# Mixer projections: new order of the double pairs, a variable drain rate for the side-work queue, and a later start for the first head's preparation

A Trainium2 kernel in Tile, reviewed for correctness before it was run.

## The reference

~~~python
import math
import jax, jax.numpy as jnp
from jax import lax
import numpy as np
D_MODEL = 1024
BATCH = 1
SEQ = 1024
DEPTH = 1
CHUNK = 64
Q_BLOCK = 128
CONV_WIDTH = D_MODEL // 2
CONV_K = 3
DA_HEADS = 4
DA_HEAD_DIM = 64
DA_V_DIM = 2 * DA_HEAD_DIM
DA_QK_WIDTH = 2 * DA_HEADS * DA_HEAD_DIM
DA_V_WIDTH = DA_HEADS * DA_V_DIM
D_FF = 2816
ROPE_THETA = 10000.0
NORM_EPS = 1e-6
LAMBDA_STD = 0.1
IN_SPLITS = [CONV_WIDTH, CONV_WIDTH, CONV_WIDTH, DA_QK_WIDTH, DA_QK_WIDTH, DA_V_WIDTH, D_MODEL, D_MODEL]
IN_WIDTH = sum(IN_SPLITS)
kernel_name = "hybrid_conv_diffattn_macaron_block"
def rms_norm(x, g):
    xf = x.astype(jnp.float32)
    y = xf * lax.rsqrt(jnp.mean(xf * xf, axis=-1, keepdims=True) + NORM_EPS)
    return (y * g.astype(jnp.float32)).astype(x.dtype)
def swiglu(x, w_gate, w_up, w_down):
    return (jax.nn.silu(x @ w_gate) * (x @ w_up)) @ w_down
def rope_tables(seq, dim):
    inv_freq = 1.0 / (ROPE_THETA ** (jnp.arange(0, dim, 2, dtype=jnp.float32) / dim))
    ang = jnp.arange(seq, dtype=jnp.float32)[:, None] * inv_freq[None, :]
    return jnp.cos(ang)[:, None, :], jnp.sin(ang)[:, None, :]
def apply_rope(x, cos, sin):
    xf = x.astype(jnp.float32)
    x1, x2 = jnp.split(xf, 2, axis=-1)
    out = jnp.concatenate([x1 * cos - x2 * sin, x2 * cos + x1 * sin], axis=-1)
    return out.astype(x.dtype)
def short_gated_conv(xc, b_gate, c_gate, conv_w):
    z = c_gate * xc
    rhs = conv_w[:, None, :].astype(z.dtype)
    zc = lax.conv_general_dilated(z, rhs, window_strides=(1,), padding=[(CONV_K - 1, 0)],
                                  dimension_numbers=('NWC', 'WIO', 'NWC'),
                                  feature_group_count=z.shape[-1])
    return b_gate * zc
def diff_attention(q, k, v, lam):
    bsz, seq = q.shape[0], q.shape[1]
    nb = seq // Q_BLOCK
    scale = 1.0 / math.sqrt(DA_HEAD_DIM)
    k_chunk = jnp.arange(seq) // CHUNK
    qb = q.reshape(bsz, nb, Q_BLOCK, 2 * DA_HEADS, DA_HEAD_DIM).transpose(1, 0, 2, 3, 4)
    def block(args):
        q_blk, blk_idx = args
        s = jnp.einsum('bqhd,bkhd->bhqk', q_blk, k).astype(jnp.float32) * scale
        q_chunk = (blk_idx * Q_BLOCK + jnp.arange(Q_BLOCK)) // CHUNK
        mask = k_chunk[None, :] <= q_chunk[:, None]
        s = jnp.where(mask[None, None], s, -jnp.inf)
        p = jax.nn.softmax(s, axis=-1).reshape(bsz, DA_HEADS, 2, Q_BLOCK, seq)
        a = p[:, :, 0] - lam * p[:, :, 1]
        return jnp.einsum('bhqk,bkhe->bqhe', a.astype(v.dtype), v)
    o = lax.map(block, (qb, jnp.arange(nb)))
    return o.transpose(1, 0, 2, 3, 4).reshape(bsz, seq, DA_HEADS, DA_V_DIM)
def setup_inputs(seed: int = 0) -> dict:
    key = jax.random.key(seed)
    ks = jax.random.split(key, 24)
    f32 = jnp.float32
    def w(k, shape, fan_in):
        return jax.random.normal(k, shape, f32) * (fan_in ** -0.5)
    def gain(k, shape):
        return 1.0 + 0.02 * jax.random.normal(k, shape, f32)
    L = DEPTH
    return {
        "x": jax.random.normal(ks[0], (BATCH, SEQ, D_MODEL), f32),
        "norm_ffn1": gain(ks[1], (L, D_MODEL)),
        "ffn1_gate": w(ks[2], (L, D_MODEL, D_FF), D_MODEL),
        "ffn1_up": w(ks[3], (L, D_MODEL, D_FF), D_MODEL),
        "ffn1_down": w(ks[4], (L, D_FF, D_MODEL), D_FF),
        "norm_mix": gain(ks[5], (L, D_MODEL)),
        "w_in": w(ks[6], (L, D_MODEL, IN_WIDTH), D_MODEL),
        "b_gate": 0.01 * jax.random.normal(ks[7], (L, 2 * D_MODEL), f32),
        "conv_w": w(ks[8], (L, CONV_K, CONV_WIDTH), CONV_K),
        "w_conv_out": w(ks[9], (L, CONV_WIDTH, D_MODEL), CONV_WIDTH),
        "lambda_q1": LAMBDA_STD * jax.random.normal(ks[10], (L, DA_HEAD_DIM), f32),
        "lambda_k1": LAMBDA_STD * jax.random.normal(ks[11], (L, DA_HEAD_DIM), f32),
        "lambda_q2": LAMBDA_STD * jax.random.normal(ks[12], (L, DA_HEAD_DIM), f32),
        "lambda_k2": LAMBDA_STD * jax.random.normal(ks[13], (L, DA_HEAD_DIM), f32),
        "subln_g": gain(ks[14], (L, DA_V_DIM)),
        "w_attn_out": w(ks[15], (L, DA_V_WIDTH, D_MODEL), DA_V_WIDTH),
        "w_o": w(ks[16], (L, D_MODEL, D_MODEL), D_MODEL),
        "norm_ffn2": gain(ks[17], (L, D_MODEL)),
        "ffn2_gate": w(ks[18], (L, D_MODEL, D_FF), D_MODEL),
        "ffn2_up": w(ks[19], (L, D_MODEL, D_FF), D_MODEL),
        "ffn2_down": w(ks[20], (L, D_FF, D_MODEL), D_FF),
        "norm_final": gain(ks[21], (D_MODEL,)),
    }
def reference(x, norm_ffn1, ffn1_gate, ffn1_up, ffn1_down, norm_mix, w_in, b_gate, conv_w,
              w_conv_out, lambda_q1, lambda_k1, lambda_q2, lambda_k2, subln_g, w_attn_out, w_o,
              norm_ffn2, ffn2_gate, ffn2_up, ffn2_down, norm_final):
    bsz, seq, _ = x.shape
    cos, sin = rope_tables(seq, DA_HEAD_DIM)
    split_pts = list(np.cumsum(IN_SPLITS)[:-1])
    h = x
    for l in range(DEPTH):
        h = h + 0.5 * swiglu(rms_norm(h, norm_ffn1[l]), ffn1_gate[l], ffn1_up[l], ffn1_down[l])
        u = rms_norm(h, norm_mix[l])
        proj = u @ w_in[l]
        xc, bg, cg, q, k, v, g_conv, g_attn = jnp.split(proj, split_pts, axis=-1)
        y_conv = short_gated_conv(xc, bg, cg, conv_w[l]) @ w_conv_out[l]
        q = apply_rope(q.reshape(bsz, seq, 2 * DA_HEADS, DA_HEAD_DIM), cos, sin)
        k = apply_rope(k.reshape(bsz, seq, 2 * DA_HEADS, DA_HEAD_DIM), cos, sin)
        v = v.reshape(bsz, seq, DA_HEADS, DA_V_DIM)
        lambda_init = 0.8 - 0.6 * math.exp(-0.3 * l)
        lam = (jnp.exp(jnp.sum(lambda_q1[l].astype(jnp.float32) * lambda_k1[l].astype(jnp.float32)))
               - jnp.exp(jnp.sum(lambda_q2[l].astype(jnp.float32) * lambda_k2[l].astype(jnp.float32)))
               + lambda_init)
        o = diff_attention(q, k, v, lam)
        o = rms_norm(o, subln_g[l]) * (1.0 - lambda_init)
        y_attn = o.reshape(bsz, seq, DA_V_WIDTH) @ w_attn_out[l]
        g_conv = jax.nn.sigmoid(g_conv + b_gate[l, :D_MODEL])
        g_attn = jax.nn.sigmoid(g_attn + b_gate[l, D_MODEL:])
        h = h + (g_conv * y_conv + g_attn * y_attn) @ w_o[l]
        h = h + 0.5 * swiglu(rms_norm(h, norm_ffn2[l]), ffn2_gate[l], ffn2_up[l], ffn2_down[l])
    return rms_norm(h, norm_final)
_drawn_inputs = setup_inputs
def setup_inputs(seed=0):
    import zlib
    import numpy as np
    out = dict(_drawn_inputs(seed))
    spreads = {}
    factors = {'norm_ffn1': 4.77,
     'b_gate': 26.346,
     'lambda_q1': 200.0,
     'subln_g': 41.768,
     'norm_ffn2': 21.657,
     'norm_final': 20.915,
     'lambda_q2': 43.28,
     'lambda_k2': 8.0}
    for name, (base, spread) in spreads.items():
        noise = np.random.default_rng([zlib.crc32(name.encode()), seed]).standard_normal(out[name].shape)
        drawn = base * np.exp(spread * noise) if base else spread * noise
        out[name] = __import__('jax').numpy.asarray(drawn.astype(out[name].dtype))
    for name, factor in factors.items():
        out[name] = (out[name] * factor).astype(out[name].dtype)
    return out
~~~

## The kernel before

This version deadlocked:

~~~text
DeadlockException: Deadlock detected!
Tile Q_783_6629 (needed by I-6630, InstDMACopy from kernel.py::206) is waiting for a slot of tag 'Q' of pool 'sb' (bufs=19); all of that tag's slots are held by Q_535_4472, Q_536_4473, Q_538_4494, Q_539_4495, Q_591_4941, Q_592_4942, Q_596_4988, Q_597_4989, Q_626_5280, Q_627_5281, Q_632_5329, Q_633_5330, Q_638_5378, Q_639_5379, Q_641_5415, Q_740_6294, Q_747_6336, Q_772_6578, Q_776_6586.
If the tiles on a line above must be live at the same time, raise bufs= for their tag or give some of them another tag.
  line 1208, in kernel: with tile.TileContext(nc, schedule_with_timeline_sim=True) as tc:
~~~

Parts that the change does not touch are left out, as marked.

~~~python
import math
from collections import deque
from contextlib import ExitStack
import numpy as np
import concourse.bass as bass
import concourse.tile as tile
from concourse import mybir
from concourse._compat import with_exitstack
from concourse.masks import make_identity
F32 = mybir.dt.float32
F32R = mybir.dt.float32r
AF = mybir.ActivationFunctionType
ALU = mybir.AluOpType
AX = mybir.AxisListType
P = 128
SEQ = 1024
TH = 512
D = 1024
DFF = 2816
NFP = DFF // 256
NWP = 20
EPS = 1e-6
HEADS = 4
LAM_INIT = 0.8 - 0.6 * math.exp(-0.3 * 0)
NEG_BIG = -1.5e38
C_G1, C_GM, C_G2, C_GF = 0, 8, 16, 24
C_BG = 32
C_CW = 48
C_SUB = 60
C_N = 61
ORDER = (2, 1, 7, 6, 4, 5, 3)
A_STEPS = {7: (((0, 0), (0, 0), (1, 0), -1),), 6: (((0, 0), (1, 1), (0, 0), -1),), 5: (((1, 0), (1, 0), (1, 1), 1),)}
A_POST = {6: (((0, 1), (0, 1), (0, 0), -1),)}
A_USE = {1: (0, 0), 2: (0, 1), 3: (0, 1), 4: (1, 1), 5: (1, 0), 6: (0, 0), 7: (0, 0)}
B_STEPS = {7: (((0, 1), (1, 1), (0, 1), -1),), 6: (((0, 0), (0, 1), (0, 0), 1),),
           4: (((1, 0), (1, 0), (0, 0), -1),), 5: (((0, 0), (1, 1), (0, 0), -1),)}
B_USE = {1: (0, 0), 2: (1, 0), 3: (1, 1), 4: (1, 0), 5: (0, 0), 6: (0, 0), 7: (0, 1), 9: (0, 1)}
CHAIN = {2: "z", 1: "x", 7: "w", 6: "x", 4: "w", 5: "x", 3: "x"}
HEADS_OF = (2, 1, 7)
TAKES = {2: (0, 0), 1: (0, 0), 7: (1, 1), 6: (1, 0), 4: (1, 0), 5: (1, 1), 3: (0, 1)}
LAST = {(0, 0): 1, (1, 0): 4, (1, 1): 5, (0, 1): 3}
A_FIRST = {2: (0, 1), 1: (0, 0), 7: (1, 0), 6: (1, 1)}
C_FIRST = {2: (0, 0), 7: (1, 1), 6: (1, 0), 3: (0, 1)}
PLAIN = {(0, 0): 1, (1, 0): 2, (0, 1): 9, (1, 1): 3}
class Operands:
# ... lines 46 to 49 left out
    def plan(self, i):
        if i in self.left or i in self.made:
            return
        self.left[i] = deque()
# ... lines 54 to 73 left out
        while l:
            l.popleft()()
        return self.made[i]
class Blocks(Operands):
    def __init__(self, k, nk):
        super().__init__(k)
        self.nk = nk
        self.q = [[None, None], [None, None]]
    def pieces(self, i):
        return self.nk
    def tiles(self, i):
        k = self.k
        hi, lo = self.made[i] = (k.t("Q", [P, self.nk, TH], F32R), k.t("Q", [P, self.nk, TH], F32R))
        def one(c):
            for dst, a, b, sign in B_STEPS.get(i, ()):
                d, a, b = (self.q[x][t][:, c, :] for x, t in (dst, a, b))
                k.tt(d, a, b, ALU.add if sign > 0 else ALU.subtract)
            x, t = B_USE[i]
            k.split(self.q[x][t][:, c, :], hi[:, c], lo[:, c], key="b")
        return [lambda c=c: one(c) for c in range(self.nk)]
class Stream(Operands):
    def __init__(self, k, src, chunks):
        super().__init__(k)
        self.src, self.chunks = src, chunks
        self.raw = {}
    def load(self, x):
        i, c = x
        j0, j1 = self.chunks[c]
        r = self.raw[x] = self.k.t("Q", [P, j1 - j0, TH], F32R)
        self.k.nc.sync.dma_start(r.bitcast(F32), self.src[i][:, j0:j1, :])
    def spans(self, x):
        j0, j1 = self.chunks[x[1]]
        return [slice(a, min(a + 2, j1 - j0)) for a in range(0, j1 - j0, 2)]
    def pieces(self, x):
        return len(self.spans(x))
    def tiles(self, x):
        k = self.k
        lo = self.raw.pop(x)
        hi = k.t("Q", list(lo.shape), F32R)
        self.made[x] = hi, lo
        return [lambda s=s: k.split(lo[:, s].bitcast(F32), hi[:, s], lo[:, s], key="b") for s in self.spans(x)]
class K:
    BUFS = {"Q": 19, "A": 4, "F": 4, "C": 10}
    AHEAD = 4
    BG = 4
    HP = 400
    def __init__(self, ctx, tc, io):
        self.tc = tc
        self.nc = tc.nc
        self.io = io
        self.n = 0
        ep = lambda **kw: ctx.enter_context(tc.tile_pool(**kw))
        self.sb = ep(name="sb", bufs=1)
        self.psum = ep(name="psum", bufs=1, space=bass.MemoryType.PSUM)
        self.dram = ep(name="dram", bufs=1, space=bass.MemoryType.DRAM)
        self.acc = {}
        self.queue = deque()
        self.bg = deque()
        self.slow = deque()
        self.rot = self.na = 0
        self.halves = deque()
        self.fixed = False
    def t(self, tag, shape, dtype=F32, bufs=None):
        self.n += 1
        return self.sb.tile(shape, dtype, tag=tag, name=f"{tag}_{self.n}", bufs=bufs or self.BUFS.get(tag, 1))
    def C(self, dtype=F32):
        return self.t("C", [P, TH], dtype)
    PS_BUFS = {"ps": 1, "sc": 2, "ot": 1, "at": 2}
    def ps(self, tag="ps"):
        self.n += 1
        w = SEQ if tag == "sc" else TH
        return self.psum.tile([P, w], F32, tag=tag, name=f"{tag}_{self.n}", bufs=self.PS_BUFS[tag])
    def psd(self):
        kind = ("sc", "at", "sc", "ps", "half", "ot", "half", "at")[self.rot % 8]
        self.rot += 1
        if kind == "half":
            return self.halves.popleft()
        r = self.ps(kind)
        if kind == "sc":
            self.halves.append(r[:, TH:])
            return r[:, :TH]
        return r
    def dt(self, name, shape):
        return self.dram.tile(shape, F32, tag=name, name=name)
    def submit(self, prep, run):
        self.queue.append((run, prep()))
        if len(self.queue) > self.AHEAD:
            self.step()
    def step(self):
        run, a = self.queue.popleft()
        run(a)
    def flush(self):
        while self.queue:
            self.step()
        self.rot, self.halves = 0, deque()
    def aside(self, n=1):
        for _ in range(min(len(self.slow), n)):
            self.slow.popleft()()
    def background(self, n=None):
        for _ in range(min(len(self.bg), n or self.BG)):
            self.bg.popleft()()
    def share(self, key, frac):
        a = self.acc.get(key, 0.0) + frac
        hit = a >= 1.0 - 1e-9
        self.acc[key] = a - 1.0 if hit else a
        return hit
    def tt(self, out, a, b, op, pool=0.0, key="tt"):
        e = self.nc.gpsimd if self.share(key, pool) else self.nc.vector
        e.tensor_tensor(out, a, b, op)
    def split(self, src, hi, lo, hi_act=1.0, lo_pool=0.0, key="s"):
        if self.share(key + "h", hi_act):
            self.nc.scalar.copy(hi, src)
        else:
            self.nc.vector.tensor_copy(hi, src)
        self.tt(lo, src, hi.bitcast(F32), ALU.subtract, lo_pool, key + "l")
    def a_sums(self, steps, get):
        for dst, a, b, sign in steps:
            self.tt(get(*dst), get(*a), get(*b), ALU.add if sign > 0 else ALU.subtract)
    def make_a(self, i, get, nk):
        self.na += 1
        o = self.t("AF"[self.na % 2], [P, 2, nk, P], F32R)
        self.split(get(*A_USE[i]), o[:, 0], o[:, 1], key="a")
        return o
    def mm3(self, ps, a, b, nk, first=True):
        hi, lo = b
        mm = lambda *x, **kw: self.nc.tensor.matmul(*x, skip_group_check=True, **kw)
        for k in range(nk):
            mm(ps, a[:, 0, k], hi[:, k], start=first and k == 0, stop=False)
            mm(ps, a[:, 0, k], lo[:, k], start=False, stop=False)
            mm(ps, a[:, 1, k], hi[:, k], start=False, stop=k == nk - 1)
    def load_raw(self, src):
        r = self.t("Q", [P, 2, 8, P])
        self.nc.sync.dma_start(r, src)
        return r
    def pair_jobs(self, raw, B, done, single=None):
        nc = self.nc
        C, bank = {}, {}
        def job(n, i):
            def prep():
                get = lambda o, k: raw[:, o, 4 * k : 4 * k + 4, :]
                self.a_sums(A_STEPS.get(i, ()), get)
                a = self.make_a(i, get, 4)
                self.a_sums(A_POST.get(i, ()), get)
                return a
            def run(a):
                b = B.get(i)
                if i in HEADS_OF:
                    bank[CHAIN[i]] = self.psd()
                ps = bank[CHAIN[i]]
                self.mm3(ps, a, b, 4, i in HEADS_OF)
                if n + 1 < len(ORDER):
                    B.plan(ORDER[n + 1])
                self.background()
                o, t = TAKES[i]
                if (o, t) not in C and LAST[o, t] == i and single is not None:
                    single(o, t, ps)
                    return
                if (o, t) not in C:
                    C[o, t] = self.C()
                    nc.scalar.copy(C[o, t], ps)
                else:
                    nc.vector.tensor_tensor(C[o, t], C[o, t], ps, ALU.add)
                if LAST[o, t] == i:
                    done(o, t, C[o, t])
                self.aside()
            return prep, run
        return [job(n, i) for n, i in enumerate(ORDER)]
    def plain_jobs(self, raws, B, dones):
        made, acc = {}, {}
        def job(x, o, t, n, kk):
            def prep():
                if t == 0:
                    self.na += 1
                    a = made[x, o, kk] = self.t("AF"[self.na % 2], [P, 2, 4, P], F32R)
                    self.split(raws[x][:, o, 4 * kk : 4 * kk + 4, :], a[:, 0], a[:, 1], key="pa")
                return made[x, o, kk]
            def run(a):
                hi, lo = B.get(PLAIN[kk, t])
                if n == 0:
                    acc[x, o, t] = self.psd()
                ps = acc[x, o, t]
                mm = self.nc.tensor.matmul
                for q in range(4):
                    mm(ps, a[:, 0, q], hi[:, q], start=n == q == 0, stop=False)
                    mm(ps, a[:, 0, q], lo[:, q], start=False, stop=False)
                    mm(ps, a[:, 1, q], hi[:, q], start=False, stop=n == 1 and q == 3)
                self.background()
                if n == 1:
                    c = self.C()
                    self.nc.scalar.copy(c, ps)
                    dones[x](o, t, c)
            return prep, run
        return [job(x, o, t, n, kk) for t in range(2) for n, kk in enumerate((t, 1 - t)) for x in range(len(raws)) for o in range(2)]
    def two(self, a, b):
        return [x for ab in zip(a, b) for x in ab]
    def res(self, nks, W, B, key, h, scale, done, ahead=None, pre=None):
        nc = self.nc
        bank = {}
        steps = [(i, c) for i in ORDER for c in range(len(nks))]
        end = len(nks) - 1
        def job(m, i, c, j):
            nk = nks[c]
            get = lambda o, k: W(o, k, c)[:, :nk, j * P : (j + 1) * P]
            both = lambda o, k: W(o, k, c)[:, :nk, j * P : (j + 2) * P]
            def prep():
                if m == 0 and j == 0:
                    B.get(key(i, c))
                if j == 0 and m + 1 < len(steps):
                    B.plan(key(*steps[m + 1]))
                if j % 2 == 0:
# ... lines 284 to 288 left out
            def run(a):
# ... lines 290 to 309 left out
                if LAST[o, t] == i != 1:
                    done(o, t, j)
                if m == len(steps) - 1 and j == 3:
                    self.fixed, self.rot, self.halves = False, 0, deque()
            return prep, run
        for m, (i, c) in enumerate(steps):
            if ahead is not None:
                for x in range(2) if m == 0 else (1,):
                    if m + x < len(steps):
                        ahead(*steps[m + x])
            if (i, c) == (5, end) and pre is not None:
# ... lines 321 to 363 left out
    def ffn_in(self, raws, B, wg, wu, gd, j0=0):
        nc = self.nc
        for j in range(j0, NFP):
            rg, ru = raws
            G = {}
# ... lines 369 to 401 left out
    CH = ((0, 3), (3, 7), (7, 11))
    def ffn_out(self, hsrc, gd, wd, done, pre=None):
        nc = self.nc
        h = done.h = [[None, None], [None, None]]
        B = Stream(self, gd, self.CH)
        W = {}
# ... lines 408 to 464 left out
class Start:
# ... lines 466 to 489 left out
    WARM = 20
# ... lines 491 to 542 left out
    def run(self, load):
        k = self.k
        XO = [(0, 0), (0, 1), (1, 0), (1, 1)]
        B = self.B.get
# ... lines 547 to 609 left out
class Mixer:
# ... lines 611 to 618 left out
        self.bd = [[d(f"bd{a}{t}", [P, 2, TH]) for t in range(2)] for a in range(2)]
    def constants(self):
        k, nc = self.k, self.k.nc
        self.ident = k.t("ident", [P, P])
        make_identity(nc, self.ident)
        mm = k.C()
        nc.gpsimd.memset(mm[:, 0:192], 0.0)
        nc.gpsimd.memset(mm[0:1, 0:64], 1.0)
        nc.gpsimd.memset(mm[0:1, 128:192], NEG_BIG)
        self.mask = k.t("msk", [P, 192], F32R)
        nc.vector.tensor_copy(self.mask, mm[:, 0:192])
        lam = k.C()
        lv = k.C()[:, 0:256]
        nc.sync.dma_start(lv, k.io["lambdas"])
        nc.vector.tensor_tensor(lam[:, 0:64], lv[:, 0:64], lv[:, 64:128], ALU.mult)
        nc.vector.tensor_tensor(lam[:, 64:128], lv[:, 128:192], lv[:, 192:256], ALU.mult)
        ls = k.t("lams", [P, 4])
        nc.vector.tensor_reduce(ls[:, 0:2], lam[:, 0:128].rearrange("p (a b) -> p a b", b=64), AX.X, ALU.add)
        nc.scalar.activation(ls[:, 2:4], ls[:, 0:2], AF.Exp)
        self.nlam = k.t("nlam", [P, 1])
        nc.vector.tensor_tensor(self.nlam, ls[:, 3:4], ls[:, 2:3], ALU.subtract)
        nc.vector.tensor_scalar(self.nlam, self.nlam, LAM_INIT, None, ALU.subtract)
        self.gsub = k.t("gsub", [P, 1])
        nc.vector.tensor_scalar(self.gsub, k.cst[:, C_SUB : C_SUB + 1], -(1.0 - LAM_INIT), None, ALU.mult)
    def rope_done(self, which, p):
        k, nc = self.k, self.k.nc
        X = {}
        def done(o, t, c):
            X[o, t] = c
            if (1 - o, t) not in X:
                return
            x1, x2 = X[0, t], X[1, t]
            cos, sin = self.cs[:, 0, t * TH : (t + 1) * TH], self.cs[:, 1, t * TH : (t + 1) * TH]
            b, d = k.C(), k.C()
            tt = k.tt
            dst = self.qk[which, p]
            def products():
                tt(b, x2, sin, ALU.mult)
                tt(d, x1, sin, ALU.mult)
                tt(x1, x1, cos, ALU.mult)
            def sums():
                tt(x2, x2, cos, ALU.mult)
                tt(x1, x1, b, ALU.subtract)
                tt(x2, x2, d, ALU.add)
                for hh, x in ((0, x1), (1, x2)):
                    for c4 in range(4):
                        nc.sync.dma_start(dst[c4, 32 * hh : 32 * hh + 32, t * TH : (t + 1) * TH], x[32 * c4 : 32 * c4 + 32, :])
            k.slow.extend((products, sums))
        return done
    def v_done(self, p):
        def done(o, t, c):
            self.k.nc.sync.dma_start(self.vd[2 * p + o][:, t * TH : (t + 1) * TH], c)
        return done
    def conv_done(self, j):
        k, nc = self.k, self.k.nc
        X, Z = {}, {}
        def done(o, t, c):
            X[o, t] = c
            if (1 - o, t) not in X:
                return
            z = Z[t] = k.t("C", [P, TH + 2])
            k.tt(z[:, 2:], X[1, t], X[0, t], ALU.mult)
            if len(Z) < 2:
                return
            nc.gpsimd.memset(Z[0][:, 0:2], 0.0)
            nc.vector.tensor_copy(Z[1][:, 0:2], Z[0][:, TH:])
            w = lambda a: k.cst[:, C_CW + 3 * j + a : C_CW + 3 * j + a + 1]
            def half(th):
                zc, z, b = X[0, th], Z[th], k.C()
                nc.sync.dma_start(b, self.bd[j // 2][th][:, j % 2])
                nc.scalar.mul(zc, z[:, 2:], w(2))
                nc.vector.scalar_tensor_tensor(zc, z[:, 1 : TH + 1], w(1), zc, ALU.mult, ALU.add)
                nc.vector.scalar_tensor_tensor(zc, z[:, 0:TH], w(0), zc, ALU.mult, ALU.add)
                def gated():
                    k.tt(zc, zc, b, ALU.mult)
                    nc.sync.dma_start(self.yd[j // 2][th][:, j % 2], zc)
                k.slow.appendleft(gated)
            k.slow.extend((lambda: half(0), lambda: half(1)))
        return done
    def bg_done(self, jp):
        k, nc = self.k, self.k.nc
        def done(o, t, c):
            nc.sync.dma_start(self.bd[jp][t][:, o, :], c)
        return done
    def gate_bias(self, w, j, o):
        c = C_BG + 8 * w + j + 4 * o
        return self.k.cst[:, c : c + 1]
    def gate_done(self, w, j):
        k, nc = self.k, self.k.nc
        def done(o, t, c):
            if w == 0:
                nc.scalar.activation(c, c, AF.Sigmoid, bias=self.gate_bias(w, j, o))
            nc.sync.dma_start(self.gd[w][j][:, 2 * o + t, :], c)
        return done
    PAIRS = ([("g", 0, j) for j in range(4)]
             + [("b", 0), ("k", 0), ("v", 0), ("q", 0), ("b", 1), ("k", 1), ("v", 1), ("q", 1)]
             + [("c", j) for j in range(4)]
             + [("g", 1, j) for j in range(4)])
    def loads(self):
        k = self.k
        return [k.load_raw(k.io["w_in"][0]), k.load_raw(k.io["w_in"][1])]
    def done(self, idx):
        pr = self.PAIRS[idx]
        return {"k": lambda: self.rope_done("k", pr[1]), "q": lambda: self.rope_done("q", pr[1]),
                "v": lambda: self.v_done(pr[1]), "c": lambda: self.conv_done(pr[1]),
                "b": lambda: self.bg_done(pr[1]), "g": lambda: self.gate_done(pr[1], pr[2])}[pr[0]]()
    def head(self, h):
        k, nc = self.k, self.k.nc
        p, c0 = h // 2, 2 * (h % 2)
        kst = k.t("Q", [P, 2, SEQ], F32R)
        v = k.t("Q", [P, 2, 8, P], F32R)
        self.kv[h] = (kst, v)
        for s in range(2):
            kds = []
            for a in range(2):
                kd = k.C()
                for r in range(2):
                    nc.sync.dma_start(kd[64 * r : 64 * r + 64, :], self.qk["k", p][c0 + s][:, a * TH : (a + 1) * TH])
                kds.append(kd)
            yield
            for a, kd in enumerate(kds):
                ks = kst[:, s, a * TH : (a + 1) * TH]
                nc.scalar.copy(ks, kd)
                nc.gpsimd.tensor_tensor(ks[64:128], kd[64:128], ks[64:128].bitcast(F32), ALU.subtract)
                yield
        vraws = []
        for a in range(2):
            vraws.append(k.C())
            nc.sync.dma_start(vraws[a], self.vd[h][:, a * TH : (a + 1) * TH])
        yield
        for a, vraw in enumerate(vraws):
            tp = k.ps("at") if h else k.psd()
            for b in range(4):
                nc.tensor.transpose(tp[:, b * P : (b + 1) * P], vraw[:, b * P : (b + 1) * P], self.ident)
            src = tp.rearrange("p (b n) -> p b n", n=P)
            k.split(src, v[:, 0, 4 * a : 4 * a + 4], v[:, 1, 4 * a : 4 * a + 4], 1.0, 0.0, "v")
            yield
    def load_q(self, h, qp):
        k, nc = self.k, self.k.nc
        p, c0 = h // 2, 2 * (h % 2)
        qraw = k.t("C", [P, 2, 256])
        for r in range(2):
            nc.sync.dma_start(qraw[64 * r : 64 * r + 64], self.qk["q", p][c0 : c0 + 2, :, qp * 256 : (qp + 1) * 256].rearrange("s f n -> f s n"))
        qs = self.qs[h, qp] = k.t("A", [P, 2, 2, 256], F32R)
        yield
        nc.scalar.copy(qs[:, 0], qraw)
        nc.gpsimd.tensor_tensor(qs[:, 1], qraw, qs[:, 0].bitcast(F32), ALU.subtract)
    def score(self, h, qp, qb, s):
        k, nc = self.k, self.k.nc
        qs, kst = self.qs[h, qp], self.kv[h][0]
        n = (2 * qp + qb + 1) * P
        sc = k.ps("sc")
        for a in range(0, n, TH):
            w = min(TH, n - a)
            for hl in range(2):
                nc.tensor.matmul(sc[:, a : a + w], qs[:, hl, s, qb * P : (qb + 1) * P], kst[:, s, a : a + w],
                                 start=hl == 0, stop=hl == 1 and a + w < n)
        nc.tensor.matmul(sc[:, n - 64 : n], self.mask[:, 0:128], self.mask[:, 128:192], start=False, stop=True)
        self.sc[h, qp, qb, s] = sc[:, :n]
    def peak(self, h, qp, qb, s):
        k, nc = self.k, self.k.nc
        sc = self.sc[h, qp, qb, s]
        if s == 0:
            self.e[h, qp, qb] = k.t("Q", [P, 2, SEQ]), k.t("sm", [P, 8], bufs=4)
        sm = self.e[h, qp, qb][1]
        nc.vector.tensor_reduce(sm[:, s : s + 1], sc, AX.X, ALU.max)
    def expo(self, h, qp, qb, s):
        k, nc = self.k, self.k.nc
        sc = self.sc.pop((h, qp, qb, s))
        e, sm = self.e[h, qp, qb]
        nc.scalar.mul(sm[:, 2 + s : 3 + s], sm[:, s : s + 1], -0.125)
        nc.scalar.activation(e[:, s, : sc.shape[1]], sc, AF.Exp, bias=sm[:, 2 + s : 3 + s], scale=0.125, accum_out=sm[:, 4 + s : 5 + s])
    def scaled(self, h, qp, qb):
        k, nc = self.k, self.k.nc
        e, sm = self.e[h, qp, qb]
        n = (2 * qp + qb + 1) * P
        nc.vector.reciprocal(sm[:, 6:7], sm[:, 4:5])
        nc.gpsimd.tensor_scalar(e[:, 0, :n], e[:, 0, :n], sm[:, 6:7], 1.0, ALU.mult, ALU.mult)
    def combine(self, h, qp, qb):
        k, nc = self.k, self.k.nc
        e, sm = self.e[h, qp, qb]
        n = (2 * qp + qb + 1) * P
        nc.vector.reciprocal(sm[:, 7:8], sm[:, 5:6])
        nc.vector.tensor_tensor(sm[:, 7:8], sm[:, 7:8], self.nlam, ALU.mult)
        nc.vector.scalar_tensor_tensor(e[:, 0, :n], e[:, 1, :n], sm[:, 7:8], e[:, 0, :n], ALU.mult, ALU.add)
    def turn(self, h, qp, i):
        k, nc = self.k, self.k.nc
        if i > qp:
            return
        tp = k.ps("at").rearrange("p (b q n) -> p b q n", b=2, q=2)
        for b in range(2):
            for qb in range(2):
# ... lines 811 to 851 left out
    def attend(self, fill, late):
# ... lines 853 to 860 left out
        last = None
        for n in range(len(units) + 2):
            u = units[n] if n < len(units) else None
            p = units[n - 1] if 0 < n <= len(units) else None
            on = lambda f, x, *a: f(*x, *a) if x is not None else None
            ql = self.load_q(*units[n + 1]) if n + 1 < len(units) else empty
            if n % 4 == 1 and n // 4 + 1 < HEADS:
                nxt = self.head(n // 4 + 1)
# ... lines 869 to 922 left out
    def plain(self, idxs, f):
        k, nc = self.k, self.k.nc
        H = {(0, 0): f.B.get(1), (1, 0): f.B.get(2), (1, 1): f.B.get(3)}
# ... lines 926 to 945 left out
        for n, (i, o) in enumerate(todo):
            a = ws
            _, w, j = self.PAIRS[i]
            for t in range(2):
# ... lines 950 to 952 left out
                for kk in range(2) if t == 0 else (1, 0):
                    hi, lo = H[kk, t]
                    for q in range(4):
                        for x, y in ((0, hi), (0, lo), (1, hi)):
                            nc.tensor.matmul(ps, a[kk][:, x, q], y[:, q], start=c == 0, stop=c == 23)
                            c += 1
                        if c == 24:
                            def ready(ps=ps, o=o, t=t, w=w, j=j):
                                g = k.C()
                                nc.scalar.copy(g, ps)
                                nc.sync.dma_start(self.gd[w][j][:, 2 * o + t, :], g)
                            self.ready = ready
                        if q % 2:
                            yield
                if t == 0 and n + 1 < len(todo):
                    ws = weights(*todo[n + 1])
                if t == 1 and o == 0 and i + 1 in idxs:
                    raw[i + 1] = k.load_raw(k.io["w_in"][i + 1])
        self.settle()
    def split_y(self, src):
        k = self.k
        r = k.t("Q", [P, 2, 2, TH], F32R)
        for j in range(2):
            k.split(src[:, j], r[:, 0, j], r[:, 1, j], 0.7, 0.4, "y")
        return r
    def merge(self, w, yq, wsrc, m):
        k, nc = self.k, self.k.nc
        def weights(n, j, o):
            raw = k.t("C", [P, 4, P])
            nc.sync.dma_start(raw, wsrc[j][:, o])
            a = k.t("FA"[n % 2] if w == 1 else "F", [P, 2, 4, P], F32R)
            k.split(raw, a[:, 0], a[:, 1], 1.0, 0.5 if w == 0 else 0.0, "ma")
            return a
        def gates(j, o, t):
            g = k.C()
            nc.sync.dma_start(g, self.gd[w][j][:, 2 * o + t, :])
            if w == 1:
                nc.scalar.activation(g, g, AF.Sigmoid, bias=self.gate_bias(w, j, o))
            return g
        todo = [(j, o) for j in range(4) for o in range(2)]
        if w == 0:
            seq = [(x, t) for n in range(0, 8, 2) for t in range(2) for x in todo[n : n + 2]]
        else:
            seq = [(x, t) for t in (1, 0) for x in todo]
        ws = {x: weights(n, *x) for n, x in enumerate(todo[:2])}
        for n, ((j, o), t) in enumerate(seq):
            g = gates(j, o, t)
            a = ws[j, o]
            self.settle()
            ps = k.psd() if self.dense else k.ps()
            c = 0
            for kk in range(4):
                if c == 6:
                    yield
                b = yq[kk // 2][t]
                for x, y in ((0, 0), (0, 1), (1, 0)):
                    nc.tensor.matmul(ps, a[:, x, kk], b[:, y, kk % 2], start=c == 0, stop=c == 11)
                    c += 1
            if len(ws) < 8 and (w == 1 or n % 4 > 1):
                ws[todo[len(ws)]] = weights(len(ws), *todo[len(ws)])
            ms = m[o][t][:, j]
            if w == 0:
                def ready(ms=ms, ps=ps, g=g):
                    nc.scalar.copy(ms, ps)
                    nc.gpsimd.tensor_tensor(ms, ms, g, ALU.mult)
                self.ready = ready
                if self.dense:
                    self.settle()
            else:
                nc.vector.tensor_tensor(g, ps, g, ALU.mult)
                k.tt(ms, ms, g, ALU.add)
            yield
    NPLAIN = 4
    def run(self, raws, f, load_h, done, pre):
        k, nc, io = self.k, self.k.nc, self.k.io
        B = f.B
        self.kv, self.qs, self.e, self.sc = {}, {}, {}, {}
        self.ready, self.dense = None, False
        raws = list(raws)
        ns = NWP - self.NPLAIN
        def project(jobs):
            for n, (p, r) in enumerate(jobs):
                if n in (2, 4) and len(raws) < ns:
                    raws.append(k.load_raw(io["w_in"][len(raws)]))
                k.submit(p, r)
        project(k.plain_jobs(raws[:2], B, [self.done(0), self.done(1)]))
        doubles = lambda idx: project(k.two(*(k.pair_jobs(raws[i], B, self.done(i)) for i in (idx, idx + 1))))
        doubles(2)
        ET = mybir.EngineType
        with k.tc.manual_schedule(engines={ET.PE, ET.DVE, ET.Activation, ET.Pool}):
            self.first = self.head(0)
            for idx in range(4, ns, 2):
                if idx == 4:
                    self.cs = k.t("Q", [P, 2, SEQ])
                    nc.sync.dma_start(self.cs, io["rope"])
                if idx == ns - 4:
                    k.slow.extend([lambda: next(self.first, None)] * 9)
                doubles(idx)
            k.flush()
            k.aside(100)
            m = [[k.t("Q", [P, 4, TH]) for t in range(2)] for a_ in range(2)]
            yq = [[None, None], [None, None]]
            def values():
                for t in range(2):
                    for a in range(2):
                        yq[a][t] = k.t("Q", [P, 2, 2, TH], F32R)
                        y = [k.C(), k.C()]
                        for j in range(2):
                            nc.sync.dma_start(y[j], self.yd[a][t][:, j])
                        yield
                        for j in range(2):
                            k.split(y[j], yq[a][t][:, 0, j], yq[a][t][:, 1, j], 1.0, 1.0, "y")
            oq = [[None, None], [None, None]]
            def normed():
                Y = {}
                for t in (1, 0):
                    Y[t] = k.t("Q", [P, 4, TH])
                    for a in range(2):
                        nc.sync.dma_start(Y[t][:, 2 * a : 2 * a + 2], self.od[a][t])
                for t in (1, 0):
                    pss = []
                    for a in range(2):
                        oq[a][t] = k.t("Q", [P, 2, 2, TH], F32R)
                    for i in range(4):
                        sq = k.C()
                        nc.scalar.activation(sq, Y[t][:, i], AF.Square)
                        pss.append(k.psd())
                        nc.tensor.matmul(pss[i], k.ones, sq, start=True, stop=True)
                        yield
                    for i in range(4):
                        y = Y[t][:, i]
                        r = k.rstd_light(pss[i], P)
                        nc.vector.scalar_tensor_tensor(y, y, self.gsub, r, ALU.mult, ALU.mult)
                        k.split(y, oq[i // 2][t][:, 0, i % 2], oq[i // 2][t][:, 1, i % 2], 1.0, 0.0, "oq")
                        yield
            def filling():
                yield from self.plain(range(ns, NWP), f)
                for _ in late:
                    pass
                yield from self.merge(0, yq, io["w_conv_out"], m)
            late = values()
            fill = filling()
            next(fill)
            self.attend(lambda: next(fill, None), late)
            self.settle()
        self.dense = True
        k.rot, k.halves = 0, deque()
        for _ in normed():
            next(fill, None)
            next(fill, None)
        for _ in fill:
            pass
        for _ in self.merge(1, oq, io["w_attn_out"], m):
            pass
        W = {}
        for o, kk in A_FIRST.values():
            W[o, kk] = k.t("Q", [P, 4, TH])
            nc.sync.dma_start(W[o, kk], io["w_o"][kk, o])
        done.h = load_h()
        Bm = Blocks(k, 4)
        Bm.q = m
        k.res([4], lambda o, kk, c: W[o, kk], Bm, lambda i, c: i, done.h, 1.0, done, None, pre)
@with_exitstack
def block_kernel(ctx, tc, io):
    k = K(ctx, tc, io)
    quads = lambda name: [[k.dt(f"{name}{o}{t}", [P, 4, TH]) for t in range(2)] for o in range(2)]
    gquads = lambda name: {i: k.dt(f"{name}{i}", [P, NFP, TH]) for i in ORDER}
    h1d, h2d = quads("h1d"), quads("h2d")
    g1d, g2d = gquads("g1d"), gquads("g2d")
    xq = [[io["x"][o, t] for t in range(2)] for o in range(2)]
    raws = {}
    k.setup()
    ET = mybir.EngineType
    with tc.manual_schedule(engines={ET.PE, ET.DVE, ET.Activation, ET.Pool}):
        f = Start(k, xq, io["ffn1_gate"][0], io["ffn1_up"][0], g1d)
        r = f.run(lambda: [k.load_raw(io[n][1]) for n in ("ffn1_gate", "ffn1_up")])
    k.ffn_in(r, f.B, io["ffn1_gate"], io["ffn1_up"], g1d, 1)
    f = FinishMix(k, C_GM, h1d)
    mix = Mixer(k)
    mix.constants()
    k.ffn_out(xq, g1d, io["ffn1_down"], f, lambda: raws.update(m=mix.loads()))
    f2 = Finish(k, C_G2, h2d)
    mix.run(raws["m"], f, lambda: k.load_h(h1d), f2,
            lambda: raws.update(f2=k.ffn_loads(io["ffn2_gate"], io["ffn2_up"])))
    k.ffn_in(raws["f2"], f2.B, io["ffn2_gate"], io["ffn2_up"], g2d)
    f = FinishOut(k, C_GF, None)
    k.ffn_out(h2d, g2d, io["ffn2_down"], f)
    k.flush()
    k.background(100)
def _pairs(w, cols):
    kt = w.shape[0] // P
    a = w.reshape(kt, P, -1, P)[:, :, cols]
    a = a.reshape(kt, P, len(cols) // 2, 2, P)
    return np.ascontiguousarray(a.transpose(2, 1, 3, 0, 4))
def _quads(w):
# ... lines 1148 to 1152 left out
def _rope():
# ... lines 1154 to 1157 left out
    return np.stack([np.tile(cos.T, (4, 1)), np.tile(sin.T, (4, 1))], axis=1)
# ... lines 1159 to 1174 left out
def kernel(**inputs):
# ... lines 1176 to 1205 left out
    io = {n: nc.dram_tensor(f"in_{n}", a.shape, F32, kind="ExternalInput").ap() for n, a in arrays.items()}
    io["out"] = nc.dram_tensor("out_0", (2, 2, P, 4, TH), F32, kind="ExternalOutput").ap()
# ... lines 1208 to 1214 left out
~~~

## The change

The earlier version ran out of "Q" slots because head 0's `kst` and `v` were prepared while four raw weight tiles were still live. The change starts that preparation one double later, when no further raw tiles are loaded. It spreads the convolution and rope pairs so that each double carries at most one of each. `aside` now takes two side jobs when more than three wait, so the backlog stays short before attention.

~~~diff
--- before.py
+++ after.py
@@ -165,10 +165,10 @@
     def flush(self):
         while self.queue:
             self.step()
         self.rot, self.halves = 0, deque()
-    def aside(self, n=1):
-        for _ in range(min(len(self.slow), n)):
+    def aside(self, n=None):
+        for _ in range(min(len(self.slow), n or (2 if len(self.slow) > 3 else 1))):
             self.slow.popleft()()
     def background(self, n=None):
         for _ in range(min(len(self.bg), n or self.BG)):
             self.bg.popleft()()
@@ -710,10 +710,10 @@
                 nc.scalar.activation(c, c, AF.Sigmoid, bias=self.gate_bias(w, j, o))
             nc.sync.dma_start(self.gd[w][j][:, 2 * o + t, :], c)
         return done
     PAIRS = ([("g", 0, j) for j in range(4)]
-             + [("b", 0), ("k", 0), ("v", 0), ("q", 0), ("b", 1), ("k", 1), ("v", 1), ("q", 1)]
-             + [("c", j) for j in range(4)]
+             + [("b", 0), ("k", 0), ("b", 1), ("q", 0), ("c", 0), ("v", 0)]
+             + [("c", 1), ("k", 1), ("c", 2), ("q", 1), ("c", 3), ("v", 1)]
              + [("g", 1, j) for j in range(4)])
     def loads(self):
         k = self.k
         return [k.load_raw(k.io["w_in"][0]), k.load_raw(k.io["w_in"][1])]
@@ -1044,9 +1044,9 @@
             for idx in range(4, ns, 2):
                 if idx == 4:
                     self.cs = k.t("Q", [P, 2, SEQ])
                     nc.sync.dma_start(self.cs, io["rope"])
-                if idx == ns - 4:
+                if idx == ns - 2:
                     k.slow.extend([lambda: next(self.first, None)] * 9)
                 doubles(idx)
             k.flush()
             k.aside(100)
~~~

## The check

The check is the build for the chip, then a run in the instruction-level simulator with its race detector on. The run must end, and the outputs must be finite and agree with the reference within bounds. The ways it can end:

A. it passes
B. a data race: two accesses to the same memory (SBUF, PSUM or DRAM) that nothing orders, a PSUM bank conflict among them
C. a semaphore race: a wait that different increments can meet, or an increment or clear that is not ordered with a wait and can change what the wait sees
D. deadlock or hang: instructions wait on each other for ever, whether the build finds the cycle, the simulator stops, or the run times out
E. NaN or inf turns up in an output or on the way
F. wrong values: finite, but they differ from the reference by more than the check allows
G. a read of memory that was never written or still holds another tile's data, or an access out of bounds
H. the build refuses the kernel: no space, an operand or instruction that the hardware rules do not allow, or a check of the builder such as low-precision accumulation
I. the chip stops the program with an error

## The review, before the run

**Q slots (19).** The old report decodes cleanly: 14 operand tiles, `cs`, raws 12, 13 and 14, and `kst` held every slot while raw 15 waited. Releasing `cs` depended on rope work queued behind the head steps.

In the new order the head steps are queued before `doubles(14)`. `len(raws) < ns` is then false, and raws 12 and 13 had their last `prep` in `doubles(12)`. Live tiles are 14 + `cs` + raws 14, 15 + `kst` + `v` = 19, which fits exactly. `cs` is released after q1's last `sums`, at run 6 of `doubles(14)`. The reported deadlock is gone.

**C slots (10).** Traced run by run, with the four-job lag of `AHEAD`.
- `doubles(10)` peaks at 8, at k1's `products`.
- Around the head steps the count is c2's two X tiles and two z tiles, q1's two X tiles, two `vraws` and c3's first C, which is 9.
- With `half(0)`'s `b` it is again 9. No deadlock in the projections.

**PSUM.** Head 0 takes two extra `psd()` turns in run 1 of `doubles(14)`. Both are copied out inside their own closure. The distance from a live x bank to the last w bank is still 3 calls of an 8-call cycle. Safe.

**DRAM order.** b0 (4) and b1 (6) precede c0..c3 (8, 10, 12, 14). k0's last `sums` runs at the start of `doubles(6)` and v0 finishes before the head's `vraws`. k1, q1 and v1 are only needed from head 2. Safe.

**Host layout.** `io["w_in"][i]` must be packed in `PAIRS` order. The packing is not shown; building it from `Mixer.PAIRS` is likely, but a fixed list would give wrong values.

**The drain of `slow`: least trust.** `half` does not finish its work. It ends with `k.slow.appendleft(gated)`, and only `gated` issues `nc.sync.dma_start(self.yd[j // 2][th][:, j % 2], zc)`. `aside` fixes its trip count once, in `range(min(len(self.slow), ...))`.

The end of `doubles(14)` = (c3, v1), run by `k.flush()`:
- Before run 13 `slow` is empty; everything earlier has drained by run 6.
- Run 13 (c3, i=3) extends `slow` to [half0, half1]. Length 2 gives one pop, half0, leaving [gated0, half1].
- Run 14 (v1, i=3) pops gated0, leaving [half1].
- `k.aside(100)` computes min(1, 100) = 1. It pops half1, which pushes gated1, and the loop ends.

So gated1 of c3 is left in the queue and `yd[1][1][:, 1]` has not been written. `values()` then executes `nc.sync.dma_start(y[j], self.yd[a][t][:, j])` for a=1, t=1, j=1.

In the visible code the next `aside()` is in `pair_jobs`' `run`, which the second feed-forward's input phase presumably uses. That is after the read. No ordering can help, because the write comes later in program order. The load in `values()` reads the simulator's NaN fill.

If gated1 does run that late, its `zc` and `b` also hold two of the ten C slots through attention, which could surface as a deadlock at build time.

The old order had the same leak, with [gated0, half1] of c3 remaining, but the deadlock hid it. Only a further drain in the unshown part of `attend` would close this.

**Numerics and dtypes.** The formulas, splits and masks are untouched. `Z[0][:, 0:2]` is set by memset and `Z[1][:, 0:2]` is copied before either half runs.

Chances: A 0.24, B 0.02, C 0.01, D 0.16, E 0.30, F 0.05, G 0.20, H 0.01, I 0.01.

Forecast: E

## The result

The version produced NaN or inf.

~~~text
NonfiniteError: yd11_3222 has 65536 nan elements, 100%
~~~

## The repair

A later version passed the same check. Against the failing version:

~~~diff
--- before.py
+++ after.py
@@ -1043,19 +1043,20 @@
             self.first = self.head(0)
             for idx in range(4, ns, 2):
                 if idx == 4:
                     self.cs = k.t("Q", [P, 2, SEQ])
                     nc.sync.dma_start(self.cs, io["rope"])
                 if idx == ns - 2:
                     k.slow.extend([lambda: next(self.first, None)] * 9)
                 doubles(idx)
             k.flush()
-            k.aside(100)
+            while k.slow:
+                k.aside()
             m = [[k.t("Q", [P, 4, TH]) for t in range(2)] for a_ in range(2)]
             yq = [[None, None], [None, None]]
             def values():
                 for t in range(2):
                     for a in range(2):
                         yq[a][t] = k.t("Q", [P, 2, 2, TH], F32R)
                         y = [k.C(), k.C()]
                         for j in range(2):
                             nc.sync.dma_start(y[j], self.yd[a][t][:, j])
~~~

## Why

**The fault.** The last piece of convolution output is still in the side-work queue when the code that reads it is issued. Two places combine to cause this.

- `half` does not finish its own job. It ends with `k.slow.appendleft(gated)`, and only `gated` writes the result: `nc.sync.dma_start(self.yd[j // 2][th][:, j % 2], zc)`.
- `aside` fixes its trip count before its first pop: `for _ in range(min(len(self.slow), n or (2 if len(self.slow) > 3 else 1))):`. Work that a popped job pushes is not added to that count. `k.aside(100)` therefore means "as many pops as entries now", not "until empty".

**The order of events.** The last double is pairs 14 and 15, which are `("c", 3)` and `("v", 1)`. Its fourteen runs alternate between the two. In `ORDER`, step 3 is last, so c3's step 3 is run 13 and v1's is run 14. The earlier backlog (head steps, c2's halves, q1's rope) is gone after run 6.

1. Run 13: `conv_done` extends the queue to [half0, half1]. Length 2 gives one pop. half0 runs and pushes, leaving [gated0, half1].
2. Run 14: one pop, gated0, leaving [half1]. `v_done` adds nothing.
3. `k.aside(100)`: min(1, 100) = 1. half1 runs and pushes gated1, and the loop ends.
4. `values()` issues `nc.sync.dma_start(y[j], self.yd[a][t][:, j])` for a=1, t=1, j=1, with gated1 still queued.

For j=3 and th=1, gated1's target is `self.yd[1][1][:, 1]`. The message names `yd11_3222` and 65536 elements, which is 128 × 512, one [P, TH] slice, all NaN. The simulator fills unwritten memory with NaN. The message does not say which of the two slices was read; the count above gives slice 1.

**Where it came from.** The drain at this point predates the change. In the old order c2 and c3 both finish in the last two runs, and the same count leaves [gated0, half1] of c3. That is not run, because the build stopped at the `Q` deadlock first. With the change as a whole that deadlock no longer occurred, and the older fault showed.

**The repair.** It replaces `k.aside(100)` with `while k.slow:` and `k.aside()`. The queue is tested again after every call: half1 runs, gated1 is found, gated1 runs, the queue is empty. The store to `yd` now precedes the load in program order, and Tile orders the two from there. This cures the fault: the missing data is written, and the check is not weakened. The loop ends because `gated` pushes nothing.

Those two lines are the whole repair. The reordered `PAIRS`, the two-pop rule and `idx == ns - 2` all stay in the passing version, so none of them by itself makes this check fail.

**Not settled.** When, or whether, gated1 ran later in the failing version is not shown.

## On a chip

Yes: the load of that `yd` slice is issued before any store to it exists in program order, so on a chip it would copy whatever bytes the DRAM held, and one of the eight [P, TH] slices of the gated convolution output, the operand of the `w_conv_out` product, could be wrong without any error. This rests on the code; nothing shown says what those bytes would be.

## The review in hindsight

The review was right, in letter and in cause. The deciding step was reading `aside` together with the job it pops: "`aside` fixes its trip count once", while `half` "does not finish its work". It then counted the last two runs and reached "It pops half1, which pushes gated1, and the loop ends", with `yd[1][1][:, 1]` unwritten. That is the tensor in the message, and its size is that slice's.

One link was stated more than shown: "Before run 13 `slow` is empty; everything earlier has drained by run 6." The count does bear it out. [sums + 9 head steps] loses two entries a run and takes in c2's two halves and q1's two rope jobs. It stands at four entries after run 1 of the last double and is empty after run 6.

The side worry that gated1's two held `C` slots could give a deadlock did not come about, since the program reached the simulator. The one escape from this fault that the review named was a further drain inside `attend`; the result shows that none came before the read.

## What to carry to other kernels

When a queue of deferred jobs is drained before its results are read, check whether a job can push another job. A loop bounded by the length at entry leaves such work behind, so drain with a test of the queue itself. Count the queue by hand through the last few producers up to the first reader. When a change lifts a build-time deadlock, trace the code after that point afresh, because the deadlocked version never ran it.
